# A change to a kernel

A Trainium2 kernel in raw Bass. Each change is traced through the code before it is run; then its result is given, and at the end why.

## The inputs

From the reference program:

~~~python
D_MODEL = 1024
BATCH = 1
SEQ = 512
DEPTH = 1
DEC_BATCH = 1
DEC_SEQ = 32
PAST_LEN = 512
CHUNK = 64
MIX_WIDTH = D_MODEL
WIDTH_A = MIX_WIDTH // 2
WIDTH_B = MIX_WIDTH - WIDTH_A
IN_COLS = 3 * WIDTH_A + 2 * WIDTH_B
CONV_A = 3
CONV_B = 31
N_KEYS = 128
N_EXPERTS = N_KEYS * N_KEYS
PEER_HEADS = 8
PEER_TOPK = 16
D_KEY = 128
PEER_BLOCK = 128
EPS = 1e-6
kernel_name = 'hymba_style_conv_hybrid_peer_stream_step'
_drawn_inputs = setup_inputs
def setup_inputs(seed: int = 0) -> dict:
    key = jax.random.key(seed)
    ks = jax.random.split(key, 20)
    f32 = jnp.float32
    def nrm(k, shape, scale):
        return jax.random.normal(k, shape, f32) * scale
    def gain(k, shape):
        return 1.0 + 0.05 * jax.random.normal(k, shape, f32)
    return {
        'x_prompt': nrm(ks[0], (BATCH, SEQ, D_MODEL), 1.0),
        'x_sample': nrm(ks[1], (DEC_BATCH, DEC_SEQ, D_MODEL), 1.0),
        'cache_conv_a': nrm(ks[2], (DEPTH, DEC_BATCH, CONV_A - 1, WIDTH_A), 1.0),
        'cache_conv_b': nrm(ks[3], (DEPTH, DEC_BATCH, CONV_B - 1, WIDTH_B), 1.0),
        'norm_mix_g': gain(ks[4], (DEPTH, D_MODEL)),
        'w_in': nrm(ks[5], (DEPTH, D_MODEL, IN_COLS), D_MODEL ** -0.5),
        'conv_a_w': nrm(ks[6], (DEPTH, CONV_A, WIDTH_A), CONV_A ** -0.5),
        'conv_b_w': nrm(ks[7], (DEPTH, CONV_B, WIDTH_B), CONV_B ** -0.5),
        'conv_b_b': nrm(ks[8], (DEPTH, WIDTH_B), 0.02),
        'conv_norm_g': gain(ks[9], (DEPTH, WIDTH_B)),
        'conv_norm_b': nrm(ks[10], (DEPTH, WIDTH_B), 0.02),
        'out_norm_a_g': gain(ks[11], (DEPTH, WIDTH_A)),
        'out_norm_b_g': gain(ks[12], (DEPTH, WIDTH_B)),
        'w_out': nrm(ks[13], (DEPTH, MIX_WIDTH, D_MODEL), MIX_WIDTH ** -0.5),
        'norm_ffn_g': gain(ks[14], (DEPTH, D_MODEL)),
        'w_q': nrm(ks[15], (DEPTH, D_MODEL, PEER_HEADS * 2 * D_KEY), D_MODEL ** -0.5),
        'sub_keys': nrm(ks[16], (DEPTH, PEER_HEADS, 2, N_KEYS, D_KEY), D_KEY ** -0.5),
        'u_experts': nrm(ks[17], (DEPTH, N_EXPERTS, D_MODEL), D_MODEL ** -0.5),
        'v_experts': nrm(ks[18], (DEPTH, N_EXPERTS, D_MODEL), PEER_HEADS ** -0.5),
        'final_norm_g': gain(ks[19], (D_MODEL,)),
    }
def setup_inputs(seed=0):
    import zlib
    import numpy as np
    out = dict(_drawn_inputs(seed))
    spreads = {}
    factors = {'conv_norm_b': 3.316}
    for name, (base, spread) in spreads.items():
        noise = np.random.default_rng([zlib.crc32(name.encode()), seed]).standard_normal(out[name].shape)
        drawn = base * np.exp(spread * noise) if base else spread * noise
        out[name] = __import__('jax').numpy.asarray(drawn.astype(out[name].dtype))
    for name, factor in factors.items():
        out[name] = (out[name] * factor).astype(out[name].dtype)
    return out
~~~

## The kernel

This version passes the check below. Parts that the changes do not touch are left out, as marked.

~~~python
from contextlib import ExitStack
import concourse.bass as bass
from concourse import mybir
F32 = mybir.dt.float32
F32R = mybir.dt.float32r
U32 = mybir.dt.uint32
I32 = mybir.dt.int32
F16 = mybir.dt.float16
ALU = mybir.AluOpType
ACT = mybir.ActivationFunctionType
AX_X = mybir.AxisListType.X
P = 128
D = 1024
KC = D // P
T_PROMPT, T_SAMPLE = 512, 32
T = T_PROMPT + T_SAMPLE
HALF = T // 2
WIDTH = 512
WC = WIDTH // P
TAPS_A, TAPS_B = 3, 31
HIST_A, HIST_B = TAPS_A - 1, TAPS_B - 1
PAD_A = 2 * HIST_A + T
PAD_B = 2 * HIST_B + T
HEADS, TOPK, NKEYS = 8, 16, 128
TILES = (T + P - 1) // P
EPS = 1e-6
RING = 4
N_IN, N_OUT, N_Q = 5 * WC, KC, 2 * HEADS
N_U = NKEYS
GROUP = 8
GROUPS = NKEYS // GROUP
N_V = GROUPS * KC
FIRST_OUT = N_IN
FIRST_Q = FIRST_OUT + N_OUT
FIRST_U = FIRST_Q + N_Q
FIRST_V = FIRST_U + N_U
N_UNITS = FIRST_V + N_V
GATE_UP = 2.0 ** 14
GT = 32
GTS = T // GT
BATCH = 4
BATCHES = GT // BATCH
U_BEFORE = 10
U_AFTER = N_U // RING - U_BEFORE - GTS
PARAMS = {}
N_PARAMS = 0
# ... lines 47 to 51 left out
CACHE_A = WC * 2 * HIST_A
N_CACHE = CACHE_A + WC * 2 * HIST_B
def build(nc, stream, x_t, params, sub_keys, y_t, caches):
    gates_dram = nc.dram_tensor("gates_dram", (GTS, P, NKEYS, GT), F32, kind="Internal").ap()
    acts_dram = nc.dram_tensor("acts_dram", (N_U, P, T), F32, kind="Internal").ap()
    with ExitStack() as ctx:
        def sb_in(stack, name, shape, dt=F32):
            return stack.enter_context(nc.sbuf_tensor(name, shape, dt))
        def sb(name, shape, dt=F32):
            return sb_in(ctx, name, shape, dt)
        def sem(name):
            return ctx.enter_context(nc.semaphore(name))
        par = sb("par", [P, N_PARAMS])
        hid = sb("hid", [P, KC, T])
        mov_hi = sb("mov_hi", [P, KC, T], F32R)
        mov_lo = sb("mov_lo", [P, KC, T], F32R)
        raw = sb("raw", [P, RING, KC * P])
        w_hi = sb("w_hi", [P, RING, KC * P], F32R)
        w_lo = sb("w_lo", [P, RING, KC * P], F32R)
# ... lines 71 to 75 left out
        std = sb("std", [P, T])
        rstd = sb("rstd", [P, T])
        cache_out = sb("cache_out", [P, N_CACHE])
        mixer = ExitStack()
        proj = sb_in(mixer, "proj", [P, N_IN, T])
# ... lines 81 to 83 left out
        nrm = sb_in(mixer, "nrm", [P, KC, T])
        sq = sb_in(mixer, "sq", [P, KC, T])
# ... lines 86 to 125 left out
        final = ExitStack()
        sq_f = sb_in(final, "sq_f", [P, KC, T])
        y_sb = sb_in(final, "y_sb", [P, KC, T])
        final.close()
        ps_unit = ctx.enter_context(nc.psum_tensor("ps_unit", [P, 4, 512], F32))
        ps_misc = ctx.enter_context(nc.psum_tensor("ps_misc", [P, 4, 512], F32))
        params_in = sem("params_in")
        x_in = sem("x_in")
        keys_in = sem("keys_in")
        raw_in = [sem(f"raw_in{s}") for s in range(RING)]
        hi_made = sem("hi_made")
        lo_made = sem("lo_made")
        unit_done = sem("unit_done")
        act_took = sem("act_took")
        dve_took = sem("dve_took")
        consts_made = sem("consts_made")
        iota_made = sem("iota_made")
        ident_made = sem("ident_made")
        sq_made = sem("sq_made")
        sum_done = sem("sum_done")
        std_made = sem("std_made")
        nrm_made = sem("nrm_made")
        mov_hi_made = sem("mov_hi_made")
        mov_lo_made = sem("mov_lo_made")
        conv_b_made = sem("conv_b_made")
        ya_made = sem("ya_made")
        centred = sem("centred")
        scaled_b = sem("scaled_b")
        silu_made = sem("silu_made")
# ... lines 155 to 175 left out
        def par_col(name, i, n=1):
            return par[:, PARAMS[name] + i:PARAMS[name] + i + n]
        def halves(ap):
            return ap.rearrange("p (a b) -> p a b", a=2)
        def unit_psum(j):
            return ps_unit[:, 2 * (j % 2):2 * (j % 2) + 2, 0:HALF]
        def sum_psum(pair_of_banks):
            return ps_misc[:, 2 * pair_of_banks:2 * pair_of_banks + 2, 0:HALF]
        @block.sync
        def _(sp):
            def load(lap, j):
                if not (isinstance(lap, int) and lap == 0):
                    sp.wait_ge(hi_made, RING * (lap - 1) + j + 1)
                    sp.wait_ge(lo_made, RING * (lap - 1) + j + 1)
                src = stream[bass.ds(RING * lap + j, 1)].rearrange("a p n -> p (a n)")
                sp.dma_start(raw[:, j, :], src).then_inc(raw_in[j], 16)
            def load_acts(half, q):
                for n in (2 * q, 2 * q + 1):
                    sp.wait_ge(act_saved[n], 16 * (half + 1))
                acts = acts_dram[bass.ds(4 * half + 2 * q, 2)].rearrange("e p t -> p e t")
                sp.dma_start(acts_in[:, q], acts).then_inc(acts_back[q], 16)
            def load_gates(pair_lap, s):
                g = gates_dram[:, :, bass.ds(4 * (2 * pair_lap + s), 4), :].rearrange("g p e t -> p g (e t)")
                sp.dma_start(gates_in[:, s].rearrange("p g e t -> p g (e t)"), g).then_inc(gates_back[s], 16)
            sp.dma_start(hid[:], x_t).then_inc(x_in, 16)
            sp.dma_start(par[:], params).then_inc(params_in, 16)
            for j in range(RING):
                load(0, j)
            with sp.Fori(1, FIRST_V // RING - 4) as lap:
                for j in range(RING):
                    load(lap, j)
            sp.wait_ge(g_saved[0], 16 * ((GTS + 1) // 2))
            sp.wait_ge(g_saved[1], 16 * (GTS // 2))
            for s in range(2):
                load_gates(0, s)
                load_acts(0, s)
            with sp.Fori(FIRST_V // RING - 4, FIRST_V // RING) as lap:
                for j in range(RING):
                    load(lap, j)
            sp.wait_ge(prod_made, 2)
            load_acts(1, 0)
            def value_lap(pair_lap, s, gates_too=True):
                v = 8 * pair_lap + 4 * s
                sp.wait_ge(prod_made, v + 4)
                if gates_too:
                    load_gates(pair_lap + 1, s)
                load_acts(2 * pair_lap + s + 1, 1)
                for j in range(RING):
                    if j == 2 and gates_too:
                        sp.wait_ge(prod_made, v + 6)
                        load_acts(2 * pair_lap + s + 2, 0)
                    load(2 * pair_lap + s + FIRST_V // RING, j)
            with sp.Fori(0, GROUPS - 1) as pair_lap:
                value_lap(pair_lap, 0)
                value_lap(pair_lap, 1)
            value_lap(GROUPS - 1, 0, gates_too=False)
            for j in range(RING):
                load(N_UNITS // RING - 1, j)
            sp.wait_ge(y_saved, 16 * KC)
            sp.wait_ge(cache_saved, 16)
        @block.gpsimd
        def _(pool):
            nc.gpsimd.memset(ones[:], 1.0).then_inc(consts_made, 1)
            nc.gpsimd.memset(eps[:], EPS).then_inc(consts_made, 1)
            nc.gpsimd.iota(iota_i[:], [[1, P]], base=0, channel_multiplier=0).then_inc(iota_made, 1)
            nc.gpsimd.memset(ident[:], 0.0).then_inc(ident_made, 1)
            pool.wait_ge(ident_made, 1)
            nc.gpsimd.affine_select(out=ident[:], in_=ident[:], compare_op=ALU.not_equal, fill=1.0, base=0,
                                    pattern=[[-1, P]], channel_multiplier=1).then_inc(ident_made, 1)
            def split_low(lap, j):
                pool.wait_ge(raw_in[j], 16 * (lap + 1))
                pool.wait_ge(hi_made, RING * lap + j + 1)
                if not (isinstance(lap, int) and lap == 0):
                    pool.wait_ge(unit_done, RING * (lap - 1) + j + 1)
                nc.gpsimd.tensor_tensor(w_lo[:, j, :], raw[:, j, :], w_hi[:, j, :].bitcast(F32),
                                        ALU.subtract).then_inc(lo_made, 1)
            for j in range(RING):
                split_low(0, j)
            with pool.Fori(1, N_UNITS // RING) as lap:
                for j in range(RING):
                    split_low(lap, j)
        @block.tensor
        def _(pe):
            def unit(lap, j, hi, lo):
                u = RING * lap + j
                pe.wait_ge(hi_made, u + 1)
                pe.wait_ge(lo_made, u + 1)
                out = unit_psum(j)
                for k in range(KC):
                    for n, (w, m) in enumerate(((w_hi, hi), (w_hi, lo), (w_lo, hi))):
                        for a in range(2):
                            last = nc.tensor.matmul(out[:, a, :], w[:, j, k * P:(k + 1) * P],
                                                    m[:, k, a * HALF:(a + 1) * HALF],
                                                    start=(k == 0 and n == 0), stop=(k == KC - 1 and n == 2))
                last.then_inc(unit_done, 1)
            def channel_sum(src, chunks, to):
                for k in range(chunks):
                    for a in range(2):
                        last = nc.tensor.matmul(sum_psum(to)[:, a, :], ones[:], src(k)[:, a * HALF:(a + 1) * HALF],
                                                start=(k == 0), stop=(k == chunks - 1))
                last.then_inc(sum_done, 1)
            pe.wait_ge(consts_made, 2)
            pe.wait_ge(sq_made, KC)
            channel_sum(lambda k: sq[:, k], KC, 0)
            pe.wait_ge(mov_hi_made, KC)
            pe.wait_ge(mov_lo_made, KC)
            for j in range(RING):
                if j >= 2:
                    pe.wait_ge(act_took, j - 1)
                unit(0, j, mov_hi, mov_lo)
            with pe.Fori(1, N_IN // RING) as lap:
                for j in range(RING):
                    pe.wait_ge(act_took, RING * lap + j - 1)
                    unit(lap, j, mov_hi, mov_lo)
            pe.wait_ge(conv_b_made, WC)
            channel_sum(lambda c: proj[:, 2 * c], WC, 0)
            pe.wait_ge(sq_made, KC + WC)
            channel_sum(lambda c: sq[:, WC + c], WC, 1)
            pe.wait_ge(std_made, 2)
            pe.wait_ge(sq_made, KC + 2 * WC)
            channel_sum(lambda c: sq[:, c], WC, 1)
            pe.wait_ge(sq_made, KC + 3 * WC)
            channel_sum(lambda c: sq[:, c], WC, 0)
            pe.wait_ge(mov_hi_made, 2 * KC)
            pe.wait_ge(mov_lo_made, 2 * KC)
            pe.wait_ge(act_took, N_IN)
            for n in range(N_OUT):
                if n >= 2:
                    pe.wait_ge(dve_took, n - 1)
                unit(FIRST_OUT // RING + n // RING, n % RING, mov_hi, mov_lo)
            pe.wait_ge(sq_made, 2 * KC + 3 * WC)
            channel_sum(lambda k: sq[:, k], KC, 0)
            pe.wait_ge(mov_hi_made, 3 * KC)
            pe.wait_ge(mov_lo_made, 3 * KC)
            pe.wait_ge(dve_took, N_OUT)
            pe.wait_ge(keys_in, 16)
            def head_scores(head, s):
                pe.wait_ge(act_took, N_IN + 2 * head + 2)
                if not (isinstance(head, int) and head == 0):
                    pe.wait_ge(scores_took, head)
                for t in range(TILES):
                    n = min(P, T - t * P)
                    for side in range(2):
                        last = nc.tensor.matmul(ps_misc[0:n, t // 2, (t % 2) * 256 + side * P:(t % 2) * 256 + side * P + P],
                                                q_ring[:, 2 * s + side, t * P:t * P + n],
                                                key_view(head, s, side), start=True, stop=True)
                last.then_inc(scores_done, 1)
            def key_view(head, s, side):
                return keys[:, bass.ds(2 * head + side, 1), :].rearrange("p a n -> p (a n)")
# ... lines 325 to 338 left out
            def u_unit(lap, j):
                pe.wait_ge(act_took, N_IN + N_Q + RING * lap + j - 1)
                unit(FIRST_U // RING + lap, j, mov_hi, mov_lo)
# ... lines 342 to 360 left out
            def gate_batch(tg, b):
                n = BATCHES * tg + b
                pe.wait_ge(hot_made, n + 1)
                if not (isinstance(tg, int) and tg == 0 and b < 4):
                    pe.wait_ge(g_took, n - 3)
                for x in range(BATCH):
                    for m, g in enumerate((gated_hi, gated_lo)):
                        last = nc.tensor.matmul(ps_misc[:, b % 4, x * P:(x + 1) * P], hot_j[:, b % 2, x],
                                                g[:, b % 2, x], start=(m == 0), stop=(m == 1))
                last.then_inc(g_done, 1)
            def gate_group(tg):
                for j in range(RING):
                    gate_batch(tg, 2 * j)
                    gate_batch(tg, 2 * j + 1)
                    u_unit(tg + U_BEFORE, j)
# ... lines 376 to 378 left out
            with pe.Fori(N_U // RING - U_AFTER, N_U // RING) as lap:
                for j in range(RING):
                    u_unit(lap, j)
            def value_group(pair_lap, s):
                g = 2 * pair_lap + s
                pe.wait_ge(prod_made, GROUP * (g + 1))
                for n in range(KC):
                    first = isinstance(pair_lap, int) and pair_lap == 0 and s == 0 and n < 2
                    if not first:
                        pe.wait_ge(dve_took, N_OUT + KC * g + n - 1)
                    unit(FIRST_V // RING + 2 * g + n // RING, n % RING, prod_hi[:, s], prod_lo[:, s])
            pe.wait_ge(act_took, N_IN + N_Q + N_U)
            value_group(0, 0)
            value_group(0, 1)
            with pe.Fori(1, GROUPS // 2) as pair_lap:
                value_group(pair_lap, 0)
                value_group(pair_lap, 1)
            pe.wait_ge(sq_made, 3 * KC + 3 * WC)
            channel_sum(lambda k: sq_f[:, k], KC, 0)
        @block.scalar
        def _(act):
            def split_high(lap, j):
                lap, j = lap + j // RING, j % RING
                act.wait_ge(raw_in[j], 16 * (lap + 1))
                if not (isinstance(lap, int) and lap == 0):
                    act.wait_ge(unit_done, RING * (lap - 1) + j + 1)
                nc.scalar.activation(w_hi[:, j, :], raw[:, j, :], ACT.Copy).then_inc(hi_made, 1)
            def take(lap, j, out, func=ACT.Copy):
                act.wait_ge(unit_done, RING * lap + j + 1)
                nc.scalar.activation(halves(out), unit_psum(j), func).then_inc(act_took, 1)
            def root(n, to, scale):
                act.wait_ge(sum_done, n)
                nc.scalar.activation(halves(std[:]), sum_psum(to), ACT.Sqrt, bias=eps[:], scale=scale).then_inc(std_made, 1)
            def mov_high(n0, chunks):
                for n, k in enumerate(chunks):
                    act.wait_ge(nrm_made, n0 + n + 1)
                    nc.scalar.activation(mov_hi[:, k], nrm[:, k], ACT.Copy).then_inc(mov_hi_made, 1)
            act.wait_ge(x_in, 16)
            act.wait_ge(consts_made, 2)
            for k in range(KC):
                nc.scalar.activation(sq[:, k], hid[:, k], ACT.Square).then_inc(sq_made, 1)
            split_high(0, 0)
            split_high(0, 1)
            root(1, 0, 1.0 / D)
            mov_high(0, range(KC))
            def mix_unit(lap, j, func):
                split_high(lap, j + 2)
                out = proj[:, bass.ds(RING * lap + j, 1)].rearrange("p a t -> p (a t)")
                take(lap, j, out, func)
# ... lines 428 to 430 left out
            with act.Fori(2 * WC // RING, N_IN // RING) as lap:
                for j in range(RING):
                    mix_unit(lap, j, ACT.Copy)
            for c in range(WC):
                act.wait_ge(ya_made, c + 1)
                nc.scalar.activation(sq[:, WC + c], proj[:, 2 * WC + 3 * c], ACT.Square).then_inc(sq_made, 1)
            root(3, 1, 1.0 / WIDTH)
            mov_high(KC, range(WC))
            act.wait_ge(cache_made, 1)
            act.dma_start(caches, cache_out[:]).then_inc(cache_saved, 16)
            for c in range(WC):
                act.wait_ge(centred, c + 1)
                nc.scalar.activation(sq[:, c], proj[:, 2 * c], ACT.Square).then_inc(sq_made, 1)
            root(4, 1, 1.0 / WIDTH)
            for c in range(WC):
                act.wait_ge(scaled_b, c + 1)
                nc.scalar.activation(proj[:, 2 * c + 1], proj[:, 2 * c], ACT.Silu, bias=par_col("conv_norm_b", c),
                                     scale=par_col("conv_norm_g", c)).then_inc(silu_made, 1)
            for c in range(WC):
                act.wait_ge(silu_made, c + 1)
                nc.scalar.activation(sq[:, c], proj[:, 2 * c + 1], ACT.Square).then_inc(sq_made, 1)
            root(5, 0, 1.0 / WIDTH)
            mov_high(KC + WC, range(WC, KC))
            for n in range(N_OUT):
                split_high(FIRST_OUT // RING, n + 2)
                act.wait_ge(dve_took, n + 1)
                nc.scalar.activation(sq[:, n], hid[:, n], ACT.Square).then_inc(sq_made, 1)
            root(6, 0, 1.0 / D)
            mov_high(2 * KC, range(KC))
            def take_scores(head):
                act.wait_ge(scores_done, head + 1)
                for b in range(2):
                    nc.scalar.activation(
                        scores[:, bass.ds(head, 1), 2 * b:2 * b + 2, :].rearrange("p a t n -> p (a t n)"),
                        ps_misc[:, b, :], ACT.Copy)
                nc.scalar.activation(
                    scores[0:T_SAMPLE, bass.ds(head, 1), TILES - 1, :].rearrange("p a n -> p (a n)"),
                    ps_misc[0:T_SAMPLE, 2, 0:2 * NKEYS], ACT.Copy).then_inc(scores_took, 1)
            def q_unit(lap, j):
                split_high(FIRST_Q // RING + lap, j + 2)
                take(FIRST_Q // RING + lap, j, q_ring[:, j])
# ... lines 472 to 484 left out
            def spill(lap, j):
                act.wait_ge(act_took, N_IN + N_Q + RING * lap + j + 1)
                dst = acts_dram[bass.ds(RING * lap + j, 1)].rearrange("a p t -> p (a t)")
                act.dma_start(dst, act_ring[:, j % 2]).then_inc(act_saved[j], 16)
            def u_unit(lap, j, first=False, between=None):
                split_high(FIRST_U // RING + lap, j + 2)
                if not first:
                    act.wait_ge(act_saved[(j + 2) % RING], 16 * (lap + j // 2))
                if between:
                    between()
                take(FIRST_U // RING + lap, j, act_ring[:, j % 2], ACT.Gelu)
                spill(lap, j)
# ... lines 497 to 511 left out
            def take_gates(tg, s, b):
                act.wait_ge(g_done, BATCHES * tg + b + 1)
                nc.scalar.activation(gates[:, s, :, BATCH * b:BATCH * (b + 1)].rearrange("p i t -> p t i"),
                                     ps_misc[:, b % 4, :].rearrange("p (t i) -> p t i", t=BATCH),
                                     ACT.Copy, scale=1.0 / GATE_UP).then_inc(g_took, 1)
            def gate_group(tg, s, first):
                for j in range(RING):
                    def between():
                        if j == 0 and not first:
                            act.wait_ge(g_saved[s], 8 * (tg - s))
                        take_gates(tg, s, 2 * j)
                        take_gates(tg, s, 2 * j + 1)
                    u_unit(U_BEFORE + tg, j, between=between)
                act.wait_ge(g_took, BATCHES * (tg + 1))
                dst = gates_dram[bass.ds(tg, 1)].rearrange("a p i t -> p (a i t)")
                act.dma_start(dst, gates[:, s].rearrange("p i t -> p (i t)")).then_inc(g_saved[s], 16)
# ... lines 528 to 536 left out
            with act.Fori(FIRST_V // RING, N_UNITS // RING - 1) as lap:
                for j in range(RING):
                    split_high(lap, j + 2)
            for j in range(2):
                split_high(N_UNITS // RING - 1, j + 2)
            for n in range(KC):
                act.wait_ge(dve_took, N_OUT + N_V - KC + n + 1)
                nc.scalar.activation(sq_f[:, n], hid[:, n], ACT.Square).then_inc(sq_made, 1)
            root(7, 0, 1.0 / D)
            for k in range(KC):
# ... lines 547 to 549 left out
        def _(dve):
            count = {"n": 0, "loop": 0}
            def step(ins):
                ins.then_inc(dve_step, 1)
                count["n"] += 1
            def settle():
                dve.wait_ge(dve_step, count["n"] + count["loop"])
            def settle_for_max():
                settle()
                dve.sem_inc(dve_step, 1)
                count["n"] += 1
            def norm_chunks(n_std, src, gains, chunks):
                dve.wait_ge(std_made, n_std)
                step(nc.vector.reciprocal(rstd[:], std[:]))
                settle()
                for k in chunks:
                    nc.vector.scalar_tensor_tensor(out=nrm[:, k], in0=src(k), scalar=gains(k), in1=rstd[:],
                                                   op0=ALU.mult, op1=ALU.mult).then_inc(nrm_made, 1)
            def mov_low(n0, chunks):
                for n, k in enumerate(chunks):
                    dve.wait_ge(mov_hi_made, n0 + n + 1)
                    dve.wait_ge(nrm_made, n0 + n + 1)
                    nc.vector.tensor_tensor(mov_lo[:, k], nrm[:, k], mov_hi[:, k].bitcast(F32),
                                            ALU.subtract).then_inc(mov_lo_made, 1)
            dve.wait_ge(params_in, 16)
            nc.vector.memset(pad_a[:, :, 0:HIST_A], 0.0)
            nc.vector.memset(pad_b[:, :, 0:HIST_B], 0.0)
            nc.vector.tensor_copy(pad_a[:, :, HIST_A + T_PROMPT:2 * HIST_A + T_PROMPT],
                                  par_col("hist_a", 0, WC * HIST_A).rearrange("p (c n) -> p c n", c=WC))
            step(nc.vector.tensor_copy(pad_b[:, :, HIST_B + T_PROMPT:2 * HIST_B + T_PROMPT],
                                       par_col("hist_b", 0, WC * HIST_B).rearrange("p (c n) -> p c n", c=WC)))
            dve.wait_ge(x_in, 16)
            norm_chunks(1, lambda k: hid[:, k], lambda k: par_col("mix_g", k), range(KC))
            mov_low(0, range(KC))
            def causal_conv(pad, hist, taps, weight, bias, out, c):
                n = hist + T
                acc = conv[:, 0:n]
                if bias is None:
                    step(nc.vector.tensor_scalar(acc, pad[:, c, 0:n], weight(0), None, ALU.mult))
                else:
                    step(nc.vector.tensor_scalar(acc, pad[:, c, 0:n], weight(0), bias, ALU.mult, ALU.add))
                settle()
                for k in range(1, taps - 1):
                    step(nc.vector.scalar_tensor_tensor(out=acc, in0=pad[:, c, k:k + n], scalar=weight(k), in1=acc,
                                                        op0=ALU.mult, op1=ALU.add))
                    settle()
                for at, to, m in ((0, 0, T_PROMPT), (T_PROMPT + hist, T_PROMPT, T_SAMPLE)):
                    last = nc.vector.scalar_tensor_tensor(
                        out=out[:, to:to + m], in0=pad[:, c, at + taps - 1:at + taps - 1 + m],
                        scalar=weight(taps - 1), in1=conv[:, at:at + m], op0=ALU.mult, op1=ALU.add)
                return last
# ... lines 601 to 609 left out
            for c in range(WC):
# ... lines 611 to 616 left out
                step(causal_conv(pad_a, HIST_A, TAPS_A, lambda k: par_col("conv_a_w", c * TAPS_A + k), None, h, c))
                settle()
                nc.vector.tensor_tensor(h, h, b, ALU.mult).then_inc(ya_made, 1)
            for pad, hist, at in ((pad_a, HIST_A, 0), (pad_b, HIST_B, CACHE_A)):
                out = cache_out[:, at:at + WC * 2 * hist].rearrange("p (c s n) -> p c s n", c=WC, s=2)
                nc.vector.tensor_copy(out[:, :, 0, :], pad[:, :, T_PROMPT:T_PROMPT + hist])
                last = nc.vector.tensor_copy(out[:, :, 1, :], pad[:, :, 2 * hist + T - hist:2 * hist + T])
            last.then_inc(cache_made, 1)
            dve.wait_ge(sum_done, 2)
            mean = conv[:, 0:T]
            step(nc.vector.tensor_scalar(halves(mean), sum_psum(0), 1.0 / WIDTH, None, ALU.mult))
            settle()
            for c in range(WC):
                nc.vector.tensor_tensor(proj[:, 2 * c], proj[:, 2 * c], mean, ALU.subtract).then_inc(centred, 1)
            norm_chunks(2, lambda c: proj[:, 2 * WC + 3 * c], lambda c: par_col("out_a_g", c), range(WC))
            mov_low(KC, range(WC))
            dve.wait_ge(std_made, 3)
            step(nc.vector.reciprocal(rstd[:], std[:]))
            settle()
            dve.wait_ge(centred, WC)
            for c in range(WC):
                nc.vector.tensor_tensor(proj[:, 2 * c], proj[:, 2 * c], rstd[:], ALU.mult).then_inc(scaled_b, 1)
            dve.wait_ge(silu_made, WC)
            norm_chunks(4, lambda k: proj[:, 2 * (k - WC) + 1], lambda k: par_col("out_b_g", k - WC), range(WC, KC))
            mov_low(KC + WC, range(WC, KC))
            for n in range(N_OUT):
                dve.wait_ge(unit_done, FIRST_OUT + n + 1)
                nc.vector.tensor_tensor(halves(hid[:, n]), halves(hid[:, n]), unit_psum(n), ALU.add).then_inc(dve_took, 1)
            dve.wait_ge(dve_took, N_OUT)
            norm_chunks(5, lambda k: hid[:, k], lambda k: par_col("ffn_g", k), range(KC))
            mov_low(2 * KC, range(KC))
            dve.wait_ge(iota_made, 1)
            dve.wait_ge(mov_lo_made, 3 * KC)
            step(nc.vector.tensor_copy(iota[:], iota_i[:]))
            settle()
# ... lines 652 to 654 left out
            LOWEST = -3.0e38
            with dve.Fori(0, HEADS) as head:
                PER_HEAD = 27
# ... lines 658 to 796 left out
            def collect(pair_lap, s, n):
                g = 2 * pair_lap + s
                dve.wait_ge(unit_done, FIRST_V + KC * g + n + 1)
                nc.vector.tensor_tensor(halves(hid[:, n]), halves(hid[:, n]), unit_psum(n), ALU.add).then_inc(dve_took, 1)
# ... lines 801 to 810 left out
            for n in range(KC):
                collect(GROUPS // 2 - 1, 1, n)
            count["n"] += 2 * N_U
            dve.wait_ge(dve_took, N_OUT + N_V)
            dve.wait_ge(std_made, 6)
            step(nc.vector.reciprocal(rstd[:], std[:]))
            settle()
            for k in range(KC):
                nc.vector.scalar_tensor_tensor(out=y_sb[:, k], in0=hid[:, k], scalar=par_col("final_g", k), in1=rstd[:],
                                               op0=ALU.mult, op1=ALU.mult).then_inc(y_made, 1)
def kernel(x_prompt, x_sample, cache_conv_a, cache_conv_b, norm_mix_g, w_in, conv_a_w, conv_b_w, conv_b_b,
           conv_norm_g, conv_norm_b, out_norm_a_g, out_norm_b_g, w_out, norm_ffn_g, w_q, sub_keys, u_experts,
# ... lines 823 to 826 left out
    def columns(w):
        w = np.asarray(w).reshape(KC, P, -1, P)
        return w.transpose(2, 1, 0, 3).reshape(-1, P, KC * P)
    def per_channel(a, chunks):
        a = np.asarray(a).reshape(chunks, P, -1)
        return a.transpose(1, 0, 2).reshape(P, -1)
    w_in_units = columns(w_in[0])
    order = [n * WC + c for c in range(WC) for n in (3, 4)] + [n * WC + c for c in range(WC) for n in (0, 1, 2)]
    u = np.asarray(u_experts[0]).reshape(NKEYS, P, KC, P).transpose(0, 3, 2, 1).reshape(N_U, P, KC * P)
    v = np.asarray(v_experts[0]).reshape(GROUPS, GROUP, P, KC, P).transpose(0, 3, 2, 1, 4).reshape(N_V, P, GROUP * P)
    stream = np.concatenate([w_in_units[order], columns(w_out[0]), columns(w_q[0]), u, v])
    x = np.concatenate([np.asarray(x_prompt[0]), np.asarray(x_sample[0])])
    x_t = np.ascontiguousarray(x.reshape(T, KC, P).transpose(2, 1, 0))
    params = np.concatenate([
# ... lines 841 to 844 left out
        per_channel(np.asarray(cache_conv_a[0, 0]).T, WC), per_channel(np.asarray(cache_conv_b[0, 0]).T, WC)], axis=1)
# ... lines 846 to 848 left out
    ins = [nc.dram_tensor(name, a.shape, mybir.dt.from_np(a.dtype), kind="ExternalInput").ap()
           for name, a in arrays.items()]
    y_t = nc.dram_tensor("y_t", (P, KC, T), F32, kind="ExternalOutput").ap()
    caches = nc.dram_tensor("caches", (P, N_CACHE), F32, kind="ExternalOutput").ap()
# ... lines 853 to 855 left out
    def cache(at, hist, which):
        c = got["caches"][:, at:at + WC * 2 * hist].reshape(P, WC, 2, hist)[:, :, which]
        return np.ascontiguousarray(c.transpose(2, 1, 0).reshape(1, 1, hist, WIDTH))
# ... lines 859 to 861 left out
~~~

## The check

Each version is built for the chip and then run in the instruction-level simulator with its race detector on. The run must end, and the outputs must be finite and agree with the reference within bounds. A version can fail by a data race, a semaphore race, a deadlock, NaN or inf, wrong values, a read of memory that it has not written, or a refusal by the build. The simulator fills memory that was never written with NaN and refuses most reads of bytes that still belong to an earlier tile.

## Change 1, to the kernel above

~~~diff
--- before.py
+++ after.py
@@ -24,12 +24,14 @@
 HEADS, TOPK, NKEYS = 8, 16, 128
 TILES = (T + P - 1) // P
 EPS = 1e-6
+XQ = 4
 RING = 4
 N_IN, N_OUT, N_Q = 5 * WC, KC, 2 * HEADS
 N_U = NKEYS
 GROUP = 8
 GROUPS = NKEYS // GROUP
 N_V = GROUPS * KC
+OUTPUTS = 2 * KC
 FIRST_OUT = N_IN
 FIRST_Q = FIRST_OUT + N_OUT
 FIRST_U = FIRST_Q + N_Q
@@ -40,7 +42,7 @@
 GTS = T // GT
 BATCH = 4
 BATCHES = GT // BATCH
-U_BEFORE = 10
+U_BEFORE = 11
 U_AFTER = N_U // RING - U_BEFORE - GTS
 PARAMS = {}
 N_PARAMS = 0
@@ -130,7 +132,7 @@
         ps_unit = ctx.enter_context(nc.psum_tensor("ps_unit", [P, 4, 512], F32))
         ps_misc = ctx.enter_context(nc.psum_tensor("ps_misc", [P, 4, 512], F32))
         params_in = sem("params_in")
-        x_in = sem("x_in")
+        x_in = [sem(f"x_in{q}") for q in range(XQ)]
         keys_in = sem("keys_in")
         raw_in = [sem(f"raw_in{s}") for s in range(RING)]
         hi_made = sem("hi_made")
@@ -142,8 +144,11 @@
         iota_made = sem("iota_made")
         ident_made = sem("ident_made")
         sq_made = sem("sq_made")
+        out_half_done = sem("out_half_done")
+        hid_made = sem("hid_made")
         sum_done = sem("sum_done")
         std_made = sem("std_made")
+        rstd_made = sem("rstd_made")
         nrm_made = sem("nrm_made")
         mov_hi_made = sem("mov_hi_made")
         mov_lo_made = sem("mov_lo_made")
@@ -197,11 +202,14 @@
             def load_gates(pair_lap, s):
                 g = gates_dram[:, :, bass.ds(4 * (2 * pair_lap + s), 4), :].rearrange("g p e t -> p g (e t)")
                 sp.dma_start(gates_in[:, s].rearrange("p g e t -> p g (e t)"), g).then_inc(gates_back[s], 16)
-            sp.dma_start(hid[:], x_t).then_inc(x_in, 16)
-            sp.dma_start(par[:], params).then_inc(params_in, 16)
+            for q in range(XQ):
+                part = slice(q * KC // XQ, (q + 1) * KC // XQ)
+                sp.dma_start(hid[:, part], x_t[:, part]).then_inc(x_in[q], 16)
+                if q == 0:
+                    sp.dma_start(par[:], params).then_inc(params_in, 16)
             for j in range(RING):
                 load(0, j)
-            with sp.Fori(1, FIRST_V // RING - 4) as lap:
+            with sp.Fori(1, FIRST_V // RING - U_AFTER + 1) as lap:
                 for j in range(RING):
                     load(lap, j)
             sp.wait_ge(g_saved[0], 16 * ((GTS + 1) // 2))
@@ -209,7 +217,7 @@
             for s in range(2):
                 load_gates(0, s)
                 load_acts(0, s)
-            with sp.Fori(FIRST_V // RING - 4, FIRST_V // RING) as lap:
+            with sp.Fori(FIRST_V // RING - U_AFTER + 1, FIRST_V // RING) as lap:
                 for j in range(RING):
                     load(lap, j)
             sp.wait_ge(prod_made, 2)
@@ -268,15 +276,17 @@
                                                     m[:, k, a * HALF:(a + 1) * HALF],
                                                     start=(k == 0 and n == 0), stop=(k == KC - 1 and n == 2))
                 last.then_inc(unit_done, 1)
-            def channel_sum(src, chunks, to):
-                for k in range(chunks):
+            def channel_sum(src, ks, chunks, to, n_sq=None):
+                for k in ks:
+                    if n_sq is not None:
+                        pe.wait_ge(sq_made, n_sq + k + 1)
                     for a in range(2):
                         last = nc.tensor.matmul(sum_psum(to)[:, a, :], ones[:], src(k)[:, a * HALF:(a + 1) * HALF],
                                                 start=(k == 0), stop=(k == chunks - 1))
-                last.then_inc(sum_done, 1)
+                    if k == chunks - 1:
+                        last.then_inc(sum_done, 1)
             pe.wait_ge(consts_made, 2)
-            pe.wait_ge(sq_made, KC)
-            channel_sum(lambda k: sq[:, k], KC, 0)
+            channel_sum(lambda k: sq[:, k], range(KC), KC, 0, 0)
             pe.wait_ge(mov_hi_made, KC)
             pe.wait_ge(mov_lo_made, KC)
             for j in range(RING):
@@ -287,27 +297,48 @@
                 for j in range(RING):
                     pe.wait_ge(act_took, RING * lap + j - 1)
                     unit(lap, j, mov_hi, mov_lo)
+            def out_unit(group, n):
+                j = n % RING
+                u = FIRST_OUT + group * WC + n
+                pe.wait_ge(hi_made, u + 1)
+                pe.wait_ge(lo_made, u + 1)
+                for o in range(2):
+                    q = KC * group + 2 * n + o
+                    if q >= 2:
+                        pe.wait_ge(dve_took, q - 1)
+                    out = unit_psum(o)
+                    for k in range(WC):
+                        for m, (w, mov) in enumerate(((w_hi, mov_hi), (w_hi, mov_lo), (w_lo, mov_hi))):
+                            for a in range(2):
+                                at = (WC * o + k) * P
+                                last = nc.tensor.matmul(out[:, a, :], w[:, j, at:at + P],
+                                                        mov[:, WC * group + k, a * HALF:(a + 1) * HALF],
+                                                        start=(k == 0 and m == 0), stop=(k == WC - 1 and m == 2))
+                    last.then_inc(unit_done if o else out_half_done, 1)
             pe.wait_ge(conv_b_made, WC)
-            channel_sum(lambda c: proj[:, 2 * c], WC, 0)
-            pe.wait_ge(sq_made, KC + WC)
-            channel_sum(lambda c: sq[:, WC + c], WC, 1)
+            channel_sum(lambda c: proj[:, 2 * c], range(WC), WC, 0)
+            channel_sum(lambda c: sq[:, WC + c], range(WC), WC, 1, KC)
+            pe.wait_ge(mov_hi_made, KC + WC)
+            pe.wait_ge(mov_lo_made, KC + WC)
+            pe.wait_ge(act_took, N_IN)
+            out_unit(0, 0)
+            out_unit(0, 1)
+            pe.wait_ge(centred, WC)
+            channel_sum(lambda c: sq[:, c], range(WC), WC, 0, KC + WC)
+            out_unit(0, 2)
+            out_unit(0, 3)
             pe.wait_ge(std_made, 2)
-            pe.wait_ge(sq_made, KC + 2 * WC)
-            channel_sum(lambda c: sq[:, c], WC, 1)
-            pe.wait_ge(sq_made, KC + 3 * WC)
-            channel_sum(lambda c: sq[:, c], WC, 0)
+            channel_sum(lambda c: sq[:, c], range(WC), WC, 1, KC + 2 * WC)
             pe.wait_ge(mov_hi_made, 2 * KC)
             pe.wait_ge(mov_lo_made, 2 * KC)
-            pe.wait_ge(act_took, N_IN)
-            for n in range(N_OUT):
-                if n >= 2:
-                    pe.wait_ge(dve_took, n - 1)
-                unit(FIRST_OUT // RING + n // RING, n % RING, mov_hi, mov_lo)
-            pe.wait_ge(sq_made, 2 * KC + 3 * WC)
-            channel_sum(lambda k: sq[:, k], KC, 0)
+            for n in range(WC):
+                out_unit(1, n)
+                if n > 0:
+                    channel_sum(lambda k: sq[:, k], range(2 * n - 2, 2 * n), KC, 0, KC + 3 * WC)
+            channel_sum(lambda k: sq[:, k], range(KC - 2, KC), KC, 0, KC + 3 * WC)
             pe.wait_ge(mov_hi_made, 3 * KC)
             pe.wait_ge(mov_lo_made, 3 * KC)
-            pe.wait_ge(dve_took, N_OUT)
+            pe.wait_ge(dve_took, OUTPUTS)
             pe.wait_ge(keys_in, 16)
             def head_scores(head, s):
                 pe.wait_ge(act_took, N_IN + 2 * head + 2)
@@ -379,22 +410,25 @@
             with pe.Fori(N_U // RING - U_AFTER, N_U // RING) as lap:
                 for j in range(RING):
                     u_unit(lap, j)
-            def value_group(pair_lap, s):
+            def value_group(pair_lap, s, final=False):
                 g = 2 * pair_lap + s
                 pe.wait_ge(prod_made, GROUP * (g + 1))
                 for n in range(KC):
                     first = isinstance(pair_lap, int) and pair_lap == 0 and s == 0 and n < 2
                     if not first:
-                        pe.wait_ge(dve_took, N_OUT + KC * g + n - 1)
+                        pe.wait_ge(dve_took, OUTPUTS + KC * g + n - 1)
                     unit(FIRST_V // RING + 2 * g + n // RING, n % RING, prod_hi[:, s], prod_lo[:, s])
+                    if final and n >= 2:
+                        channel_sum(lambda k: sq_f[:, k], (n - 2,), KC, 0, 2 * KC + 3 * WC)
             pe.wait_ge(act_took, N_IN + N_Q + N_U)
             value_group(0, 0)
             value_group(0, 1)
-            with pe.Fori(1, GROUPS // 2) as pair_lap:
+            with pe.Fori(1, GROUPS // 2 - 1) as pair_lap:
                 value_group(pair_lap, 0)
                 value_group(pair_lap, 1)
-            pe.wait_ge(sq_made, 3 * KC + 3 * WC)
-            channel_sum(lambda k: sq_f[:, k], KC, 0)
+            value_group(GROUPS // 2 - 1, 0)
+            value_group(GROUPS // 2 - 1, 1, final=True)
+            channel_sum(lambda k: sq_f[:, k], range(KC - 2, KC), KC, 0, 2 * KC + 3 * WC)
         @block.scalar
         def _(act):
             def split_high(lap, j):
@@ -413,9 +447,9 @@
                 for n, k in enumerate(chunks):
                     act.wait_ge(nrm_made, n0 + n + 1)
                     nc.scalar.activation(mov_hi[:, k], nrm[:, k], ACT.Copy).then_inc(mov_hi_made, 1)
-            act.wait_ge(x_in, 16)
             act.wait_ge(consts_made, 2)
             for k in range(KC):
+                act.wait_ge(x_in[k * XQ // KC], 16)
                 nc.scalar.activation(sq[:, k], hid[:, k], ACT.Square).then_inc(sq_made, 1)
             split_high(0, 0)
             split_high(0, 1)
@@ -431,17 +465,23 @@
             with act.Fori(2 * WC // RING, N_IN // RING) as lap:
                 for j in range(RING):
                     mix_unit(lap, j, ACT.Copy)
+            first_out = FIRST_OUT // RING
+            split_high(first_out, 2)
+            split_high(first_out, 3)
             for c in range(WC):
                 act.wait_ge(ya_made, c + 1)
                 nc.scalar.activation(sq[:, WC + c], proj[:, 2 * WC + 3 * c], ACT.Square).then_inc(sq_made, 1)
+            mov_high(KC, range(WC))
             root(3, 1, 1.0 / WIDTH)
-            mov_high(KC, range(WC))
             act.wait_ge(cache_made, 1)
             act.dma_start(caches, cache_out[:]).then_inc(cache_saved, 16)
             for c in range(WC):
                 act.wait_ge(centred, c + 1)
                 nc.scalar.activation(sq[:, c], proj[:, 2 * c], ACT.Square).then_inc(sq_made, 1)
-            root(4, 1, 1.0 / WIDTH)
+            split_high(first_out + 1, 0)
+            split_high(first_out + 1, 1)
+            act.wait_ge(rstd_made, 2)
+            root(4, 0, 1.0 / WIDTH)
             for c in range(WC):
                 act.wait_ge(scaled_b, c + 1)
                 nc.scalar.activation(proj[:, 2 * c + 1], proj[:, 2 * c], ACT.Silu, bias=par_col("conv_norm_b", c),
@@ -449,11 +489,14 @@
             for c in range(WC):
                 act.wait_ge(silu_made, c + 1)
                 nc.scalar.activation(sq[:, c], proj[:, 2 * c + 1], ACT.Square).then_inc(sq_made, 1)
-            root(5, 0, 1.0 / WIDTH)
             mov_high(KC + WC, range(WC, KC))
-            for n in range(N_OUT):
-                split_high(FIRST_OUT // RING, n + 2)
-                act.wait_ge(dve_took, n + 1)
+            root(5, 1, 1.0 / WIDTH)
+            split_high(first_out + 1, 2)
+            split_high(first_out + 1, 3)
+            for n in range(KC):
+                if n in (2, 4):
+                    split_high(FIRST_Q // RING, n // 2 - 1)
+                act.wait_ge(hid_made, n + 1)
                 nc.scalar.activation(sq[:, n], hid[:, n], ACT.Square).then_inc(sq_made, 1)
             root(6, 0, 1.0 / D)
             mov_high(2 * KC, range(KC))
@@ -537,10 +580,10 @@
             with act.Fori(FIRST_V // RING, N_UNITS // RING - 1) as lap:
                 for j in range(RING):
                     split_high(lap, j + 2)
-            for j in range(2):
-                split_high(N_UNITS // RING - 1, j + 2)
             for n in range(KC):
-                act.wait_ge(dve_took, N_OUT + N_V - KC + n + 1)
+                if n < 2:
+                    split_high(N_UNITS // RING - 1, n + 2)
+                act.wait_ge(dve_took, OUTPUTS + N_V - KC + n + 1)
                 nc.scalar.activation(sq_f[:, n], hid[:, n], ACT.Square).then_inc(sq_made, 1)
             root(7, 0, 1.0 / D)
             for k in range(KC):
@@ -560,8 +603,8 @@
                 count["n"] += 1
             def norm_chunks(n_std, src, gains, chunks):
                 dve.wait_ge(std_made, n_std)
-                step(nc.vector.reciprocal(rstd[:], std[:]))
-                settle()
+                nc.vector.reciprocal(rstd[:], std[:]).then_inc(rstd_made, 1)
+                dve.wait_ge(rstd_made, n_std)
                 for k in chunks:
                     nc.vector.scalar_tensor_tensor(out=nrm[:, k], in0=src(k), scalar=gains(k), in1=rstd[:],
                                                    op0=ALU.mult, op1=ALU.mult).then_inc(nrm_made, 1)
@@ -578,7 +621,8 @@
                                   par_col("hist_a", 0, WC * HIST_A).rearrange("p (c n) -> p c n", c=WC))
             step(nc.vector.tensor_copy(pad_b[:, :, HIST_B + T_PROMPT:2 * HIST_B + T_PROMPT],
                                        par_col("hist_b", 0, WC * HIST_B).rearrange("p (c n) -> p c n", c=WC)))
-            dve.wait_ge(x_in, 16)
+            for q in range(XQ):
+                dve.wait_ge(x_in[q], 16)
             norm_chunks(1, lambda k: hid[:, k], lambda k: par_col("mix_g", k), range(KC))
             mov_low(0, range(KC))
             def causal_conv(pad, hist, taps, weight, bias, out, c):
@@ -617,32 +661,60 @@
                 step(causal_conv(pad_a, HIST_A, TAPS_A, lambda k: par_col("conv_a_w", c * TAPS_A + k), None, h, c))
                 settle()
                 nc.vector.tensor_tensor(h, h, b, ALU.mult).then_inc(ya_made, 1)
+                dve.wait_ge(ya_made, c + 1)
+                nc.vector.tensor_scalar(nrm[:, c], h, par_col("out_a_g", c), None, ALU.mult).then_inc(nrm_made, 1)
             for pad, hist, at in ((pad_a, HIST_A, 0), (pad_b, HIST_B, CACHE_A)):
                 out = cache_out[:, at:at + WC * 2 * hist].rearrange("p (c s n) -> p c s n", c=WC, s=2)
                 nc.vector.tensor_copy(out[:, :, 0, :], pad[:, :, T_PROMPT:T_PROMPT + hist])
                 last = nc.vector.tensor_copy(out[:, :, 1, :], pad[:, :, 2 * hist + T - hist:2 * hist + T])
             last.then_inc(cache_made, 1)
+            mov_low(KC, range(WC))
             dve.wait_ge(sum_done, 2)
             mean = conv[:, 0:T]
             step(nc.vector.tensor_scalar(halves(mean), sum_psum(0), 1.0 / WIDTH, None, ALU.mult))
             settle()
             for c in range(WC):
                 nc.vector.tensor_tensor(proj[:, 2 * c], proj[:, 2 * c], mean, ALU.subtract).then_inc(centred, 1)
-            norm_chunks(2, lambda c: proj[:, 2 * WC + 3 * c], lambda c: par_col("out_a_g", c), range(WC))
-            mov_low(KC, range(WC))
+            rstd_a, rstd_b, part = proj[:, 2 * WC + 1], proj[:, 2 * WC + 2], (proj[:, 2 * WC + 4], proj[:, 2 * WC + 5])
+            def add_output(q, factor):
+                n = FIRST_OUT + q // 2
+                if q % 2:
+                    dve.wait_ge(unit_done, n + 1)
+                else:
+                    dve.wait_ge(out_half_done, q // 2 + 1)
+                k = q % KC
+                nc.vector.tensor_tensor(halves(part[q % 2]), unit_psum(q), halves(factor), ALU.mult).then_inc(dve_took, 1)
+                dve.wait_ge(dve_took, q + 1)
+                ins = nc.vector.tensor_tensor(hid[:, k], hid[:, k], part[q % 2], ALU.add)
+                if q < KC:
+                    step(ins)
+                else:
+                    ins.then_inc(hid_made, 1)
+            dve.wait_ge(std_made, 2)
+            nc.vector.reciprocal(rstd_a, std[:]).then_inc(rstd_made, 1)
+            dve.wait_ge(rstd_made, 2)
+            for q in range(WC):
+                add_output(q, rstd_a)
             dve.wait_ge(std_made, 3)
-            step(nc.vector.reciprocal(rstd[:], std[:]))
-            settle()
+            nc.vector.reciprocal(rstd[:], std[:]).then_inc(rstd_made, 1)
+            dve.wait_ge(rstd_made, 3)
             dve.wait_ge(centred, WC)
             for c in range(WC):
                 nc.vector.tensor_tensor(proj[:, 2 * c], proj[:, 2 * c], rstd[:], ALU.mult).then_inc(scaled_b, 1)
-            dve.wait_ge(silu_made, WC)
-            norm_chunks(4, lambda k: proj[:, 2 * (k - WC) + 1], lambda k: par_col("out_b_g", k - WC), range(WC, KC))
+            for q in range(WC, KC):
+                add_output(q, rstd_a)
+            for c in range(WC):
+                dve.wait_ge(silu_made, c + 1)
+                nc.vector.tensor_scalar(nrm[:, WC + c], proj[:, 2 * c + 1], par_col("out_b_g", c), None,
+                                        ALU.mult).then_inc(nrm_made, 1)
             mov_low(KC + WC, range(WC, KC))
-            for n in range(N_OUT):
-                dve.wait_ge(unit_done, FIRST_OUT + n + 1)
-                nc.vector.tensor_tensor(halves(hid[:, n]), halves(hid[:, n]), unit_psum(n), ALU.add).then_inc(dve_took, 1)
-            dve.wait_ge(dve_took, N_OUT)
+            dve.wait_ge(std_made, 4)
+            nc.vector.reciprocal(rstd_b, std[:]).then_inc(rstd_made, 1)
+            dve.wait_ge(rstd_made, 4)
+            settle()
+            for q in range(KC, OUTPUTS):
+                add_output(q, rstd_b)
+            dve.wait_ge(hid_made, KC)
             norm_chunks(5, lambda k: hid[:, k], lambda k: par_col("ffn_g", k), range(KC))
             mov_low(2 * KC, range(KC))
             dve.wait_ge(iota_made, 1)
@@ -811,10 +883,10 @@
             for n in range(KC):
                 collect(GROUPS // 2 - 1, 1, n)
             count["n"] += 2 * N_U
-            dve.wait_ge(dve_took, N_OUT + N_V)
+            dve.wait_ge(dve_took, OUTPUTS + N_V)
             dve.wait_ge(std_made, 6)
-            step(nc.vector.reciprocal(rstd[:], std[:]))
-            settle()
+            nc.vector.reciprocal(rstd[:], std[:]).then_inc(rstd_made, 1)
+            dve.wait_ge(rstd_made, 6)
             for k in range(KC):
                 nc.vector.scalar_tensor_tensor(out=y_sb[:, k], in0=hid[:, k], scalar=par_col("final_g", k), in1=rstd[:],
                                                op0=ALU.mult, op1=ALU.mult).then_inc(y_made, 1)
@@ -834,7 +906,9 @@
     order = [n * WC + c for c in range(WC) for n in (3, 4)] + [n * WC + c for c in range(WC) for n in (0, 1, 2)]
     u = np.asarray(u_experts[0]).reshape(NKEYS, P, KC, P).transpose(0, 3, 2, 1).reshape(N_U, P, KC * P)
     v = np.asarray(v_experts[0]).reshape(GROUPS, GROUP, P, KC, P).transpose(0, 3, 2, 1, 4).reshape(N_V, P, GROUP * P)
-    stream = np.concatenate([w_in_units[order], columns(w_out[0]), columns(w_q[0]), u, v])
+    w_out_units = np.asarray(w_out[0]).reshape(2, WC, P, KC // 2, 2, P).transpose(0, 3, 2, 4, 1, 5)
+    w_out_units = w_out_units.reshape(N_OUT, P, KC * P)
+    stream = np.concatenate([w_in_units[order], w_out_units, columns(w_q[0]), u, v])
     x = np.concatenate([np.asarray(x_prompt[0]), np.asarray(x_sample[0])])
     x_t = np.ascontiguousarray(x.reshape(T, KC, P).transpose(2, 1, 0))
     params = np.concatenate([
~~~

### Trace

1. Hunks in order.
 - Constants: XQ=4, OUTPUTS=16, U_BEFORE=11, so U_AFTER=32-11-17=4.
 - Semaphores: x_in becomes four; out_half_done, hid_made and rstd_made are new.
 - SP: hid arrives in four DMAs; the lap split becomes 43-4+1=40.
 - PE: channel_sum takes chunk ranges and waits sq_made per chunk; out_unit replaces unit for w_out with two half-K groups; the last value group is peeled and interleaved with the final sum.
 - ACT: splits, roots and mov_high are reordered; root(4) reads bank pair 0 and root(5) pair 1; end splits are interleaved.
 - DVE: normalisation A and B is applied after the projection, with rstd_a, rstd_b and part in proj chunks 9, 10, 12, 13.
 - Host: w_out is relaid.

2. Does the w_out layout match its use? Reshape (2,4,P,4,2,P) is [group,k,p,n,o,col]; the transpose gives [group,n,p,o,k,col]. Unit 4*group+n holds block (4*o+k)*P, as `at = (WC * o + k) * P` reads. The row is group*512+k*128+p, matching `mov[:, WC * group + k`. The output chunk is 2n+o, which is `k = q % KC` with q=8*group+2n+o. The per-token factor commutes with the contraction, and the gains sit in nrm. Values agree.

3. Counts. sq_made: 8, 12 (ya), 16 (centred), 20 (silu), 28 (hid), 36 (final). PE offsets 0, KC=8, KC+WC=12, 16, KC+3WC=20, 2KC+3WC=28 match. sum_done runs 1 (x), 2 (mean), 3 (ya), 4 (variance), 5 (silu), 6, 7, as the root calls ask. std_made 1..6 pairs with rstd_made 1..6: norm_chunks(1), rstd_a, rstd at 3, rstd_b, norm_chunks(5), final. nrm_made and mov counts are 8, 12, 16, 24. dve_took rises once per add_output, to 16=OUTPUTS, then per collect. unit_done rises only for o=1, so eight times, keeping FIRST_Q=28.

4. Do the mixer waits form a cycle? PE: sums 2 and 3, then out_unit(0,0) waits mov 12 and act_took 20. ACT reaches mov_high(KC) after split(5,2), split(5,3) (unit_done 19 and 20, already met) and the ya squares. DVE's mov_low precedes its sum_done 2 wait and needs only that mov_high. root(3) needs sum_done 3, available before out_unit. out_unit(0,1) has q=2, needing dve_took 1: DVE add_output(0) needs std_made 2 and out_half_done 1, both reached. ACT's split(6,0) and split(6,1) need unit_done 21 and 22, both from those two units. Sum 4 needs centred squares, which ACT issued before those splits. No cycle so far.

5. Second part: DVE after q=3 waits std_made 3 from root(4), which needs sum_done 4 and rstd_made 2. PE out_unit(0,2) asks dve_took 3 and 4: met by q=2,3. DVE scales, then q=4..7 needs units 22 and 23, whose splits were early. Silu squares give sum 5. DVE's per-chunk nrm gives mov 16. root(5) gives std_made 4, rstd_b, then q=8. out_unit(1,0) asks dve_took 7 and 8, met. out_unit(1,1) asks 9, from q=8. Closed.

6. Group 1 interleave: after out_unit(1,1) PE sums chunks 0,1, needing hid_made 1,2, from q=8,9. At n=2 ACT first does split(7,0): unit_done 25, met by out_unit(1,0); load(7,0) needs hi_made and lo_made 25, and the pool's low split needs unit_done 21. At n=4 split(7,1) needs unit_done 26. out_unit(1,2) and (1,3) need splits (6,2), (6,3), issued before the squares. The last call sums chunks 6,7. Progress holds.

7. PSUM. ps_unit pair o: q waits dve_took q-1, so the multiply of q-2 has drained that pair; the first use waits act_took 20. Sum 4 overwrites pair 0 after `pe.wait_ge(centred, WC)`, which follows the mean read. Sum 5 overwrites pair 1 after std_made 2. Sum 6 overwrites pair 0: root(4) precedes mov_high(KC+WC) on ACT, and PE waits mov_hi_made 16. The sum group stays open across out_unit, but that writes ps_unit, in other banks; the Trainium skill limits what a starting matmul clears to its own bank and quadrants. Scores follow mov 24, hence root(6).

8. SBUF reuse. std: root(4) waits rstd_made 2; root(5) follows scaled_b, which follows reciprocal 3; root(6) follows hid_made, which follows reciprocal 4. sq[0..3]: silu squares come after root(4) waited sum_done 4; hid squares after root(5) waited sum_done 5. mov[0..3] is rewritten after ACT's take waited unit_done 20, and mov_lo follows mov_hi_made. nrm[0..3] is rewritten after mov_low(0) waited all ACT copies.

9. Are chunks 9, 10, 12, 13 free? With h at 8,11,14,17 they are gate chunks of c=0,1; from chunk 8 up, ACT's squares read only the h chunks. The DVE lines 611-616 that read the gates are left out, but the last use precedes ya_made, which DVE waits. part[q%2] is rewritten at q+2 after add q and after waiting multiply q+1; Vector is a strict FIFO and the Trainium skill says the next operation starts only after the pipe empties. Its warning concerns read-after-write: the pairs on part, the rstd factors and ya have dve_took, rstd_made or ya_made between, and hid from q to q+8 has settle(), counting the eight steps.

10. Operands: the new multiply has one PSUM input and writes SBUF in fp32; matmuls are 272 columns within a bank. Legal. Each x_in semaphore has one DMA; DVE waits all four, ACT per chunk.

11. U_BEFORE=11: the last gate group rides u lap 27, stream lap 38, splitting ahead to (39,1). SP loads through lap 39 before waiting g_saved 144 and 128. load(39,3) needs hi_made 156, split(38,3), inside that group. Laps 40..42 follow. The hot_batch and some ACT loops are left out; nothing printed carries the old 10.

12. Tail: N_UNITS=300. split(74,2) needs unit_done 295, value unit n=2, issued before PE's first final sum. split(74,3) needs 296, unit n=3, before the sum of chunk 1; load(74,3) needs hi_made 296, from split(73,3). Units n=6,7 need exactly those splits, which ACT issues before squares 0 and 1. sq_f chunk 0 still waits on collect 0; only the intervening split wait changed from 296 to 295, while PE keeps reading the products through unit 299 either way. Pair 0 of ps_misc was freed by gate takes before act_took N_IN+N_Q+N_U.

13. Later aliasing buffers over proj: the DVE reads of part end before hid_made 8, norm_chunks(5) and mov_high(2*KC). The allocation and key load lines are left out.

14. No fault emerges. The riskiest access is part and the rstd factors in reused proj chunks, closed by `dve.wait_ge(ya_made, c + 1)` and `dve.wait_ge(dve_took, q + 1)`. The forecast is a pass, with residual doubt over unseen lines.

Verdict before the run: it passes the check (chance of passing: 85 in 100).

### Result

The version passed the check.

## Why change 1 passed

A near version deadlocked:

~~~text
DeadlockException: Deadlock detected!
simulate(): machine quiescent with 29 timeline(s) still parked — deadlock:
  core 0 I-399: parked on SemWait { wait: SyncWait { sync_type: semaphore, id: 157, ant_name: Some("y_saved"), wait_mode: sem_ge_imm, wait_value: Some(128), wait_reg: None }, receive_overhead_ns: 0 }
  core 0 I-466: parked on SemWait { wait: SyncWait { sync_type: semaphore, id: 110, ant_name: Some("hi_made"), wait_mode: sem_ge_reg, wait_value: None, wait_reg: Some("Pool_tmp_462") }, receive_overhead_ns: 8 }
[cut]
~~~

From that version to this one:

~~~diff
--- before.py
+++ after.py
@@ -581,7 +581,7 @@
                 for j in range(RING):
                     split_high(lap, j + 2)
-            for j in range(2):
-                split_high(N_UNITS // RING - 1, j + 2)
             for n in range(KC):
+                if n < 2:
+                    split_high(N_UNITS // RING - 1, n + 2)
                 act.wait_ge(dve_took, OUTPUTS + N_V - KC + n + 1)
                 nc.scalar.activation(sq_f[:, n], hid[:, n], ACT.Square).then_inc(sq_made, 1)
~~~

The riskiest place is the end of the value phase. With `final=True`, PE interleaves `channel_sum` with the last group, so unit n=3 is queued behind the sum of chunk 0, which waits `sq_made` 29. ACT makes that increment with the first `sq_f` square.

In the near version both end splits stand before that square. `split_high(74, 3)` waits `unit_done` 4*73+3+1 = 296, which unit n=3 (stream unit 295) supplies. ACT waits for PE and PE waits for ACT: a cycle on every schedule.

The message prints SP waiting for `y_saved` 128 and Pool for `hi_made`. Likely these are victims: Pool's last low split needs `hi_made` 300, the increment of the blocked split, and SP's count is of the stores of `y_t`, which come after the final sum (the caches were stored earlier). The printed part does not show the PE or ACT wait.

Here `if n < 2:` puts one split before each of the first two squares. `split_high(74, 2)` needs 295, given by unit n=2, before the first sum. Square 0 needs `dve_took` 137, from collect 0. Then unit n=3 gives 296 before the sum of chunk 1. Units n=6 and n=7 still get `hi_made` 299 and 300 in time. The deciding rule, that each engine takes its stream in order, is the Trainium skill's (PSUM — Partial Sum Buffer): ScalarE's queue is strictly first in, first out, and matmuls start and complete in program order.

The trace in hindsight. Step 12 decided it: 295 comes from n=2, before the first sum, and 296 from n=3, before the sum of chunk 1, and the place of that second wait is what separates the versions. It did not state the cycle that the other order would make.

Step 9 is false in "the next operation starts only after the pipe empties": the Vector page adds that a next op that is not held starts earlier. The rewrite of `part` at q+2 does come after the wait on multiply q+1.

Steps 9, 11 and 13 rest partly on left-out lines: the last read of the gate chunks, the ACT loops around the gate groups, and the key load and later buffers. The pass settles these in the simulator; on a chip, not run.

To carry over. When a reduction is interleaved into a PE loop, check, for each wait that stands, on the engine that feeds it, ahead of the increment a step of the reduction waits for, that the PE increment it needs is issued before that step.
